# A change to a kernel

A Trainium2 kernel in raw Bass. Each change is traced through the code before it is run; then its result is given, and at the end why.

## The inputs

From the reference program:

~~~python
D_MODEL = 2048
BATCH = 1
SEQ = 512
DEPTH = 1
HEAD_DIM = D_MODEL // 16
N_HEADS_MOBA = 6
N_HEADS_FOX = 6
N_HEADS_MEM = 4
W_MOBA = N_HEADS_MOBA * HEAD_DIM
W_FOX = N_HEADS_FOX * HEAD_DIM
W_MEM = N_HEADS_MEM * HEAD_DIM
MIX_WIDTH = W_MOBA + W_FOX + W_MEM
IN_WIDTH = 4 * W_MOBA + 4 * W_FOX + N_HEADS_FOX + 2 * W_MEM
N_MEM = 256
MOBA_BLOCK = 256
MOBA_TOPK = 3
MOBA_Q_CHUNK = 16
FOX_Q_BLOCK = 128
T5_BUCKETS = 32
T5_MAX_DIST = 128
EPS = 1e-6
NEG = -1e30
kernel_name = "hybrid_moba_fox_memory_parallel_heads"
_drawn_inputs = setup_inputs
def setup_inputs(seed: int = 0) -> dict:
    key = jax.random.key(seed)
    ks = jax.random.split(key, 11)
    f32 = jnp.float32
    x = jax.random.normal(ks[0], (BATCH, SEQ, D_MODEL), f32)
    mem = jax.random.normal(ks[1], (BATCH, N_MEM, D_MODEL), f32)
    w_in = jax.random.normal(ks[2], (DEPTH, D_MODEL, IN_WIDTH), f32) * D_MODEL ** -0.5
    b_forget = 2.0 + 0.5 * jax.random.normal(ks[3], (DEPTH, N_HEADS_FOX), f32)
    w_mem_kv = jax.random.normal(ks[4], (DEPTH, D_MODEL, 2 * W_MEM), f32) * D_MODEL ** -0.5
    w_out = jax.random.normal(ks[5], (DEPTH, MIX_WIDTH, D_MODEL), f32) * MIX_WIDTH ** -0.5
    g_pre = 1.0 + 0.1 * jax.random.normal(ks[6], (DEPTH, D_MODEL), f32)
    g_post = 1.0 + 0.1 * jax.random.normal(ks[7], (DEPTH, D_MODEL), f32)
    g_mem = 1.0 + 0.1 * jax.random.normal(ks[8], (DEPTH, D_MODEL), f32)
    rel_bias = 0.5 * jax.random.normal(ks[9], (N_HEADS_MOBA, T5_BUCKETS), f32)
    return {"x": x, "mem": mem, "w_in": w_in, "b_forget": b_forget, "w_mem_kv": w_mem_kv,
            "w_out": w_out, "g_pre": g_pre, "g_post": g_post, "g_mem": g_mem,
            "rel_bias": rel_bias}
def setup_inputs(seed=0):
    import zlib
    import numpy as np
    out = dict(_drawn_inputs(seed))
    spreads = {}
    factors = {'g_mem': 2.897}
    for name, (base, spread) in spreads.items():
        noise = np.random.default_rng([zlib.crc32(name.encode()), seed]).standard_normal(out[name].shape)
        drawn = base * np.exp(spread * noise) if base else spread * noise
        out[name] = jnp.asarray(drawn.astype(out[name].dtype))
    for name, factor in factors.items():
        out[name] = (out[name] * factor).astype(out[name].dtype)
    return out
~~~

## The kernel

This version passes the check below. Parts that the changes do not touch are left out, as marked.

~~~python
import math
from contextlib import ExitStack
import numpy as np
import concourse.bass as bass
from concourse import mybir
F32 = mybir.dt.float32
F32R = mybir.dt.float32r
BF16 = mybir.dt.bfloat16
ALU = mybir.AluOpType
ACTF = mybir.ActivationFunctionType
AX_X = mybir.AxisListType.X
P = 128
D = 2048
S = 512
T2 = S // 2
KT = D // P
KH = KT // 2
QB = S // P
NMEM = 256
MB = NMEM // P
DH = 128
NA, NB, NM = 6, 6, 4
# ... lines 23 to 39 left out
STRIPS_MEM = 2 * NM
# ... lines 41 to 50 left out
TOK_A, TOK_B, TOK_C, TOK_D, TOK_E, TOK_F, TOK_G = range(7)
R11, R21, R22, R12 = range(4)
WHOLE = {TOK_A: 0, TOK_D: 1, TOK_F: 2}
LATE = {TOK_B: 0, TOK_C: 1, TOK_E: 2, TOK_G: 3}
Y_PART = {TOK_A: (0, 0), TOK_B: (0, 0), TOK_D: (1, 0), TOK_E: (0, 1), TOK_F: (1, 1), TOK_G: (1, 0)}
Y_ORDER = [TOK_A, TOK_D, TOK_B, TOK_C, TOK_E, TOK_G, TOK_F]
LATE_ORDER = [TOK_B, TOK_C, TOK_E, TOK_G]
PIECE_OF = {TOK_A: R11, TOK_D: R12, TOK_G: R22}
SUM_OF = {TOK_B: 0, TOK_C: 1, TOK_E: 2, TOK_F: 3}
SUM_USER = [TOK_B, TOK_C, TOK_E, TOK_F]
DRAM_SUM = {TOK_B: ((1, 0), (1, 1)), TOK_C: (None, (0, 0)), TOK_E: ((0, 0), (1, 0)), TOK_F: (None, (0, 1))}
# ... lines 62 to 73 stand in the diff
def quarters_of(p):
    return [n for n in range(len(SUM_QUARTERS)) if 2 + 3 * n // 4 == p]
def operand(p, i):
# ... lines 77 to 79 left out
OUT_PRODUCTS = [(0, TOK_A), (0, TOK_D), (1, TOK_A)] + [
    (g, i) for g in range(OUT_GROUPS) for i in (TOK_B, TOK_C, TOK_E, TOK_F) + ((TOK_D,) if g else ()) + (TOK_G,)]
STEPS = [(g, i, j) for g, i in OUT_PRODUCTS for j in ((0, 2, 3, 1) if (g, i) == (0, TOK_D) else range(SUBS))]
STEP_OF = {step: n for n, step in enumerate(STEPS)}
# ... lines 84 to 128 left out
def build(nc, x, mem, w_in, b_forget, w_mem_kv, w_out, g_pre, g_post, g_mem, rel_bias, buckets, out):
    ctx = ExitStack()
    with ctx:
# ... lines 132 to 151 left out
        vT, vT_at = place("vT", [P, S], F32)
# ... lines 153 to 171 left out
        stage, _ = place("stage", [P, 4, D], F32, at=ws_at)
        parts_f32, _ = place("parts_f32", [P, 4, KH, 2, T2], F32, at=late_at)
        pT_mem, _ = place("pT_mem", [P, 2, MB, S], F32R, at=pT_at)
        kmv, kmv_at = place("kmv", [P, 4 * NM, NMEM], F32R, at=pT_at + 4 * 2 * MB * S)
        waste, _ = place("waste", [P, D], BF16, at=kmv_at + 4 * 8 * NMEM)
        waste_mem, _ = place("waste_mem", [P, D], BF16, at=kmv_at + 4 * 12 * NMEM)
        rstd_mem, _ = place("rstd_mem", [P, NMEM], F32, at=sm_at)
        rstd_diag, _ = place("rstd_diag", [P, MB, P], F32, at=sm_at + 4 * NMEM)
        k_mem, _ = place("k_mem", [P, NMEM], F32, at=bias_low_at)
        gain_rows, _ = place("gain_rows", [KT, 2, P], F32, at=bias_low_at + 4 * NMEM)
# ... lines 182 to 191 left out
        gpost, _ = place("gpost", [P, D], F32, at=gate_at)
        o_sb = [place("o_sb0", [P, QB, 2, S], F32, at=pT_at)[0], place("o_sb1", [P, QB, 2, S], F32, at=tok_at)[0]]
        xres = [place(f"xres{s}", [P, D], F32, at=at)[0]
                for s, at in enumerate([late_at + 4 * D * n for n in (2, 3, 0, 1)])]
# ... lines 196 to 198 left out
            both = both_parts(i)
            return both[:, :, 0], both[:, :, 1]
        def token_f32(i):
# ... lines 202 to 207 stand in the diff
            return p >= NM
        def merge_count(p, i):
            return 3 * (p - NM) + [TOK_D, TOK_F, TOK_G].index(i) + 1
        def pb(name):
            return ctx.enter_context(nc.psum_tensor(name, [P, S], F32))
        d_ps = [pb("d_ps0"), pb("d_ps1")]
        c_ps = pb("c_ps")
        e_ps = pb("e_ps")
# ... lines 216 to 219 left out
        v_mem_ps = [c_ps, e_ps]
# ... lines 221 to 238 left out
        gain_rows_landed = sem("gain_rows_landed")
        mem_landed = [[sem(f"mem_landed{t}{h}") for h in range(2)] for t in range(MB)]
# ... lines 241 to 257 left out
        used = sem("used")
        mem_free = sem("mem_free")
# ... lines 260 to 266 left out
        late_f32 = sem("late_f32")
# ... lines 268 to 274 left out
        rstd_spread = sem("rstd_spread")
        k_taken = sem("k_taken")
# ... lines 277 to 299 left out
        k_hi = sem("k_hi")
# ... lines 301 to 338 left out
        def token_tile(t):
            return mem[0, P * t:P * (t + 1), :] if t < MB else x[0, P * (t - MB):P * (t - MB + 1), :]
# ... lines 341 to 373 left out
        def product_done(engine, g, i, b):
            if b == 0:
                engine.wait_ge(half_done, OUT_PRODUCTS.index((g, i)) + 1)
            else:
                engine.wait_ge(used, product_end(g, i))
# ... lines 379 to 385 left out
        def _(sp):
            def load_tile(t):
                if t == 4:
                    sp.wait_ge(bank_turned, 8)
                    sp.wait_ge(squares_done, 1)
# ... lines 391 to 401 stand in the diff
                    sp.wait_ge(lo_done, out_operand(STEPS[before - PIECES]) + 1)
                elif before >= MEM_PIECES:
                    p, j = divmod(before - MEM_PIECES, 4)
                    if j == R22:
                        sp.wait_ge(lo_done, operand(p, TOK_G) + 1)
                    else:
                        sp.wait_ge(sum_done, 4 * p + (4 if j == R12 else 3))
                elif before >= 0:
                    sp.wait_ge(lo_done, before + 1)
                sp.dma_start(raw_tile(m).rearrange("p (k n) -> p k n", n=src.shape[-1]), src
                             ).then_inc(raw_landed[m % RAW], 16)
            for t in range(STRIPS_MEM):
# ... lines 414 to 419 left out
                if t == 2:
                    sp.dma_start(relT[0:BUCKETS], rel_bias.rearrange("h b -> b h"),
                                 allow_slow_non_contiguous=True).then_inc(rel_landed, 16)
                    sp.dma_start(hot[:], buckets).then_inc(rel_landed, 16)
                    sp.dma_start(bfor[:], b_forget.rearrange("a h -> h a"),
                                 allow_slow_non_contiguous=True).then_inc(forget_landed, 16)
                    sp.dma_start(wf_raw[:], w_in_v[:, :, COL_F:COL_F + NB]).then_inc(forget_landed, 16)
            def store_y(head):
                sp.wait_ge(y_raw, head.hh + 1)
                sp.dma_start(y_dram[P * head.y_tile:P * (head.y_tile + 1), :], ybuf[:]).then_inc(y_stored, 16)
            def load_bias(head):
                a = head.a
                if a > 0:
                    sp.wait_ge(negmax_ready, head.scores)
# ... lines 434 to 437 left out
                sp.dma_start(bias[:], src).then_inc(bias_landed, 16)
            def copy_quarter(n):
                g, i, j = SUM_QUARTERS[n]
                if n > 1:
                    sp.wait_ge(sum_added, 16 * (n - 1))
                src = sum_dram[g, CHAINED[i]] if i in CHAINED else w_out_block(g, *DRAM_SUM[i][0])
                sp.dma_start(rows_of(sum_dram[g, i], j), rows_of(src, j)).then_inc(sum_copied[n % 2], 16)
            for p in range(PAIRS):
# ... lines 446 to 456 left out
                if p == NM + 1:
                    sp.wait_ge(f_scan, 1)
                    sp.dma_start(negc_dram, fbuf[:, 1, :]).then_inc(negc_stored, 16)
                    sp.wait_ge(negc_stored, 16)
# ... lines 461 to 465 left out
                if p == 0:
                    sp.wait_ge(table_copied, 2)
                    sp.dma_start(table_dram, table[:]).then_inc(table_stored, 16)
                if p == 1:
                    sp.wait_ge(table_stored, 16)
# ... lines 471 to 473 left out
                if p == NM:
                    sp.wait_ge(toep_stored, 16)
            store_y(ABHead(NAB - 2))
            def load_steps(first, end):
                for n in range(first, end):
                    g, i, j = STEPS[n]
                    if i in SUM_OF and j == 0:
                        sp.wait_ge(sum_added, 16 * (SUM_QUARTERS.index((g, i, SUBS - 1)) + 1))
                    load(PIECES + n, rows_of(out_block(g, i), j).rearrange("(e p) n -> p e n", p=P))
            def load_y(i):
                k, t = Y_PART[i]
                sp.wait_ge(used, operand(last_pair, i) + 1)
# ... lines 486 to 488 left out
            sp.wait_ge(y_stored, 16 * (NH - 1))
# ... lines 490 to 501 left out
            def load_x(s):
                sp.dma_start(xres[s][:], x[0, P * s:P * (s + 1), :]).then_inc(xres_landed[s], 16)
            sp.wait_ge(used, product_end(1, TOK_B))
# ... lines 505 to 507 left out
            sp.wait_ge(used, product_end(1, TOK_C))
# ... lines 509 to 511 left out
            for n, s in enumerate((2, 3, 0, 1)):
                for j in range(OCH):
                    sp.wait_ge(final_done, OCH * n + j + 1)
                    sp.dma_start(out[0, P * s:P * (s + 1), S * j:S * (j + 1)], result_tile(s, j)
                                 ).then_inc(out_stored, 16)
            sp.wait_ge(out_stored, 16 * OCH * QB)
        @block.tensor
        def _(pe):
            def three(dst, lhs, rhs, start, stop):
                pe.matmul(dst, lhs[0], rhs[0], start=start, stop=False, skip_group_check=True)
                pe.matmul(dst, lhs[1], rhs[0], start=False, stop=False, skip_group_check=True)
                return pe.matmul(dst, lhs[0], rhs[1], start=False, stop=stop, skip_group_check=True)
# ... lines 524 to 531 stand in the diff
                    for k in range(KH):
# ... lines 533 to 539 stand in the diff
                        between()
            def product(p, i):
                bank = {TOK_B: e_ps, TOK_F: e_ps, TOK_D: c_ps}.get(i, d_ps[p % 2])
                if i == TOK_A and p >= 2:
                    second_taken(pe, p - 2)
                if i == TOK_B and p == 0:
                    pe.wait_ge(v_ready, NM)
                if i == TOK_B and p >= 1:
# ... lines 548 to 574 left out
                last.then_inc(used, 1)
            def turn_tiles(pair, half):
                for b in range(4 * half, 4 * half + 4):
                    n = 8 * pair + b
                    if b % 4 == 0:
                        for i in range(2):
                            if pair == 0:
                                pe.wait_ge(mem_landed[i][half], 16)
# ... lines 583 to 588 left out
                    for j in range(2):
                        kt = 2 * b + j
# ... lines 591 to 594 left out
            def turn_v_mem(m):
                pe.wait_ge(mem_free, NM + m + 1)
                if m > 1:
                    pe.wait_ge(v_ready, m - 1)
                for b in range(MB):
                    last = pe.transpose(v_mem_ps[m % 2][:, P * b:P * (b + 1)], vT[:, P * b:P * (b + 1)], ident[:])
                last.then_inc(v_turned, 1)
# ... lines 602 to 648 left out
            def prob_times_v(head):
                pe.wait_ge(pt_ready, head.pt + (2 if head.memory else 3))
                pe.wait_ge(v_ready, head.v + 1)
                bank = pt_ps[0]
                nb = MB if head.memory else QB
                for hl_v, hl_p in ((0, 0), (1, 0), (0, 1)):
                    for kb in range(nb):
                        first = 0 if head.memory else P * kb
                        if head.memory:
                            v = kmv[:, 2 * NM + 2 * head.m + hl_v, P * kb:P * (kb + 1)]
                        else:
                            v = kv[:, S * (2 + hl_v) + P * kb:S * (2 + hl_v) + P * (kb + 1)]
                        last = pe.matmul(bank[:, first:S], v, pT[:, hl_p, kb, first:S] if not head.memory else
                                         pT_mem[:, hl_p, kb, first:S],
                                         start=(hl_v, hl_p, kb) == (0, 0, 0), stop=(hl_p == 1 and kb == nb - 1),
                                         skip_group_check=True)
                last.then_inc(pv_done, 1)
# ... lines 666 to 671 stand in the diff
            pe.wait_ge(pool_consts, 1)
            for i in range(WARM_UP):
                pe.matmul(mem_ps[i % 4][:], waste[:, 0:P], waste[:, 0:S], start=True, stop=True)
            pe.wait_ge(pool_consts, 4)
            pe.wait_ge(gain_rows_landed, 32)
            for i in range(2):
                pe.transpose(d_ps[0][:, KT * i:KT * (i + 1)], gain_rows[:, i], ident[0:KT, 0:KT]
                             ).then_inc(gain_turned, 1)
# ... lines 680 to 698 stand in the diff
                if t > NM:
                    turn_v_mem(t - 1 - NM)
            pe.wait_ge(bank_taken, TURNS - 3)
            pe.wait_ge(wf_ready, 1)
            def forget_gates(which, i, cols, first=False, final=False):
                halves = token_operand(i)
                for k in range(KH):
                    for h in range(2):
                        last = pe.matmul(f_ps[0:38, cols], wf[:, which, k], halves[h][:, k], start=first and k + h == 0,
                                         stop=final and k == KH - 1 and h == 1, skip_group_check=True)
# ... lines 709 to 717 stand in the diff
                head = head_before(p)
                if head is None:
                    return
# ... lines 721 to 730 stand in the diff
                        scores(head, (0, 1))
                    if i == 4:
# ... lines 733 to 743 left out
            for p in range(PAIRS):
                for i in range(PRODUCTS):
                    product(p, i)
                    if p == 0 and i == TOK_D:
                        pe.wait_ge(late_ready, LATE_ORDER.index(TOK_E) + 1)
                        forget_gates(2, TOK_E, slice(T2, S), final=True).then_inc(f_done, 1)
                    attention(p, i)
            def out_passes(g, i, j, b, bank):
                w = out_slot((g, i, j)).rearrange("p h (e n) -> p h e n", e=2)
                hi, lo = token_operand(i)
                cols = slice(P * b, P * (b + 1))
# ... lines 755 to 780 left out
            for n, (g, i, j) in enumerate(STEPS):
                bank = {TOK_D: out_c, TOK_B: out_e, TOK_F: out_e}.get(i, out_d[g])
# ... lines 783 to 792 left out
                if n == 1:
                    for b in range(2):
                        before_block(g, i, b)
                        for k in range(2):
# ... lines 797 to 799 left out
                            if b == 1:
                                last.then_inc(used, 1)
# ... lines 802 to 814 left out
                last.then_inc(used, 1)
# ... lines 816 to 834 left out
        def _(act):
            def hi(n, dst, src):
                act.activation(dst, src, ACTF.Copy).then_inc(hi_done, 1)
            def hi_mem(n):
                act.wait_ge(raw_landed[n % RAW], 16 * (n // RAW + 1))
                if n >= RING:
                    act.wait_ge(used, n - RING + 1)
                hi(n, ring[:, n % RING, 0], raw_tile(n))
# ... lines 843 to 866 left out
            def squares(t):
                if t >= MB:
                    act.wait_ge(stage_landed[t - MB], 16)
                    act.wait_ge(squares_done, t - 1)
                act.activation(waste[:], stage[:, t % 4], ACTF.Square, accum_out=sq[:, t:t + 1]
                               ).then_inc(squares_done, 1)
            def root(count, col, n=1, source=squares_done):
                act.wait_ge(source, count)
                act.activation(stat[:, 1, col:col + n], sq[:, col:col + n], ACTF.Sqrt, scale=1.0 / D, bias=eps[:]
                               ).then_inc(root_done, 1)
            def hi_memory(b0, b1):
                for b in range(b0, b1):
                    act.wait_ge(bank_turned, b + 1)
                    for j in range(2):
                        kt = 2 * b + j
                        last = act.activation(mem_tile(0, kt), turn_ps(0, b)[:, T2 * j:T2 * (j + 1)],
                                              ACTF.Copy, scale=gains[:, 0, kt:kt + 1])
                    last.then_inc(bank_hi, 1)
            def take_tokens(pair, half):
                for b in range(4 * half, 4 * half + 4):
                    act.wait_ge(bank_turned, 8 * pair + b + 1)
                    for j in range(2):
                        kt = 2 * b + j
# ... lines 890 to 903 left out
            def hi_late(i):
                if i == TOK_B:
                    act.wait_ge(used, MEM_PIECES)
                    act.wait_ge(bank_taken, TURNS)
                if i == TOK_G:
                    act.wait_ge(late_f32, 1)
                act.activation(late[:, LATE[i], :, 0], token_f32(i), ACTF.Copy).then_inc(late_hi, 1)
            def take_product(p, i):
                if i in (TOK_A, TOK_B, TOK_C):
                    act.wait_ge(used, operand(p, i) + 1)
                cols = slice(0, S if packed(p) else T2)
                parts = slice(0, 2 if packed(p) else 1)
                if i == TOK_A:
                    if p > 0:
                        first_taken(act, p - 1, 0)
                    act.activation(c_ps[:, cols], d_ps[p % 2][:, cols], ACTF.Copy, scale=-1.0).then_inc(c_seeded, 1)
                if i == TOK_B:
                    if p > 0:
                        late_half_taken(p - 1)
                    act.activation(five[:, parts], halves(e_ps)[:, parts], ACTF.Copy, scale=-1.0).then_inc(five_taken, 1)
                if i == TOK_C:
# ... lines 925 to 928 left out
                    act.activation(one_six[:, parts], halves(d_ps[p % 2])[:, parts], ACTF.Copy).then_inc(six_taken, 1)
# ... lines 930 to 934 left out
            def low_half(p, i):
                act.wait_ge(used, operand(p, i) + 1)
# ... lines 937 to 940 left out
                bank = {TOK_D: c_ps, TOK_F: e_ps, TOK_G: d_ps[p % 2]}[i]
                act.activation(one_six[:, int(i == TOK_F)], bank[:, T2:S], ACTF.Copy).then_inc(low_taken, 1)
            def first_strip(p, i):
                half, bank = (0, c_ps) if i == TOK_D else (1, e_ps)
                cols = slice(T2 * half, T2 * (half + 1))
# ... lines 946 to 949 left out
                else:
                    act.wait_ge(used, operand(p, i) + 1)
# ... lines 952 to 954 left out
                act.activation(q[:, 0, cols], bank[:, 0:T2], ACTF.Copy, scale=SCALE).then_inc(q_hi, 1)
            def second_strip(p, i):
                late = i == TOK_E
                cols = slice(T2, S) if late else slice(0, T2)
# ... lines 959 to 961 left out
                else:
                    if packed(p):
                        act.wait_ge(merged, merge_count(p, TOK_G))
                    else:
                        act.wait_ge(used, operand(p, i) + 1)
                    src = d_ps[p % 2][:, 0:T2]
                if p >= NM and (p - NM) % 2 == 0:
                    if late:
                        act.wait_ge(scores_done, ABHead((p - NM) // 2).scores)
                    act.activation(kv[:, cols], src, ACTF.Copy).then_inc(k_hi, 1)
# ... lines 972 to 975 left out
                act.activation(gate[:, cols], src, ACTF.Tanh, scale=0.5).then_inc(gate_tanh, 1)
            def hi_v(count, dst, src):
                act.wait_ge(v_turned, count + 1)
                act.activation(dst, src, ACTF.Copy).then_inc(v_hi, 1)
            def hi_v_mem(m):
                hi_v(m, kmv[:, 2 * NM + 2 * m], v_mem_ps[m % 2][:, 0:NMEM])
            def exps(head, i):
                act.wait_ge(negmax_ready, head.scores + i + 1)
                if head.memory:
# ... lines 985 to 988 left out
                    for qb in (2 * i, 2 * i + 1):
                        cols = slice(NMEM * (qb % 2), NMEM * (qb % 2 + 1))
# ... lines 991 to 997 left out
            def normalise(head, pair):
                act.wait_ge(rinv_ready, 2 * head.hh + pair + 1)
                for qb in (2 * pair, 2 * pair + 1):
                    if head.memory:
                        part_ = prob[:, pair, NMEM * (qb % 2):NMEM * (qb % 2 + 1)]
                    else:
                        part_ = prob[:, qb % 2, 0:P * (qb + 1)]
                    act.activation(part_, part_, ACTF.Copy, scale=rinv[:, qb:qb + 1]).then_inc(prob_ready, 1)
            def hi_pt(head, g):
                act.wait_ge(pt_turned, head.pt + g + 1)
                for src, kbs, qs in turned(g, head.memory):
                    last = act.activation(turned_p(head.memory)[:, 0, kbs, qs],
# ... lines 1010 to 1058 stand in the diff
                    act.activation(wf[:, 0, :, 0:NB], wf_raw[:, 0:KH], ACTF.Copy, scale=-1.0)
# ... lines 1060 to 1069 stand in the diff
                if i in (TOK_D, TOK_F, TOK_G) and packed(p):
                    low_half(p, i)
                if i in (TOK_D, TOK_F):
# ... lines 1073 to 1075 left out
            def after_operand(p, i):
# ... lines 1077 to 1082 left out
                if p == 0 and i == TOK_E:
                    act.wait_ge(f_done, 1)
                    act.activation(fbuf[:, 1], f_ps[32:32 + NB, :], ACTF.Copy).then_inc(f_low, 1)
                if p == 0 and i == TOK_G:
                    act.wait_ge(f_neg, 1)
                    act.activation(fbuf[:, 1], fbuf[:, 2], ACTF.Exp).then_inc(f_exp, 1)
                head = head_before(p)
                if head is not None and head.memory:
                    if i == 1:
                        exps(head, 0)
                        exps(head, 1)
# ... lines 1094 to 1100 stand in the diff
                    if i == 2:
                        exps(head, 0)
                        exps(head, 1)
# ... lines 1104 to 1139 left out
            def square(g, i, b):
# ... lines 1141 to 1153 left out
                act.activation(waste_o[:], src, ACTF.Square, accum_out=part[:, s, n:n + 1]).then_inc(part_done, 1)
            def out_taken(g, i):
                if i == TOK_A:
# ... lines 1157 to 1160 left out
                    for b in range(2):
                        product_done(act, g, i, b)
                        act.activation(out_c[b][:], out_d[g][b][:], ACTF.Copy, scale=-1.0).then_inc(out_seeded, 1)
                if i == TOK_B:
# ... lines 1165 to 1168 left out
                    for b in range(2):
                        product_done(act, g, i, b)
                        act.activation(out_five[:, b], out_e[b][:], ACTF.Copy, scale=-1.0).then_inc(out_five_taken, 1)
                if i == TOK_C:
                    if g > 0:
                        act.wait_ge(out_less_six, 2 * g)
                    for b in range(2):
                        product_done(act, g, i, b)
                        act.activation(out_six[:, b], out_d[g][b][:], ACTF.Copy).then_inc(out_six_taken, 1)
# ... lines 1178 to 1223 left out
        def _(dve):
            steps = [0]
            def chain(ins):
                steps[0] += 1
                ins.then_inc(stat_step, 1)
                dve.wait_ge(stat_step, steps[0])
            def minus(dst, a_, hi_):
                return dve.tensor_tensor(dst, a_, hi_.bitcast(F32), ALU.subtract)
            def lo_mem(n):
                dve.wait_ge(hi_done, n + 1)
                minus(ring[:, n % RING, 1], raw_tile(n), ring[:, n % RING, 0]).then_inc(lo_done, 1)
            def add_weights(p, i):
                if i not in SUM_OF:
                    return
                s = SUM_OF[i]
                for j in {0: (R21, R22), 1: (R11,), 2: (R11, R21), 3: (R12,)}[s]:
                    m = piece(p, j)
                    dve.wait_ge(raw_landed[m % RAW], 16 * (m // RAW + 1))
                before = 4 * p + s - SUMS
                if before >= 0:
                    dve.wait_ge(lo_done, operand(before // 4, SUM_USER[before % 4]) + 1)
                if s == 1:
                    dve.wait_ge(sum_done, 4 * p + 1)
                elif s == 3:
                    dve.wait_ge(sum_done, 4 * p + 2)
                elif s == 0 and p > 0:
                    dve.wait_ge(sum_done, 4 * p)
                one, two = {0: (raw_tile(piece(p, R21)), raw_tile(piece(p, R22))),
                            1: (sum_tile(p, 0), raw_tile(piece(p, R11))),
                            2: (raw_tile(piece(p, R11)), raw_tile(piece(p, R21))),
                            3: (sum_tile(p, 1), raw_tile(piece(p, R12)))}[s]
                dve.tensor_tensor(sum_tile(p, s), one, two, ALU.add).then_inc(sum_done, 1)
            def lo_operand(p, i):
                n = operand(p, i)
                dve.wait_ge(hi_done, n + 1)
                src = sum_tile(p, SUM_OF[i]) if i in SUM_OF else raw_tile(piece(p, PIECE_OF[i]))
                minus(ring[:, n % RING, 1], src, ring[:, n % RING, 0]).then_inc(lo_done, 1)
            def lo_out(step):
                dve.wait_ge(hi_done, out_operand(step) + 1)
                slot = out_slot(step)
                minus(slot[:, 1], raw_tile(out_piece(step)), slot[:, 0]).then_inc(lo_done, 1)
            def rstd(count, col, meanwhile=lambda: None, n=1):
                c = slice(col, col + n)
                dve.tensor_scalar(stat[:, 0, c], sq[:, c], 1.0 / D, EPS, ALU.mult, ALU.add)
                meanwhile()
                dve.wait_ge(root_done, count)
                chain(dve.reciprocal(stat[:, 2, c], stat[:, 1, c]))
                if n == 1:
                    chain(dve.scalar_tensor_tensor(out=stat[:, 3, c], in0=stat[:, 2, c], scalar=stat[:, 2, c],
                                                   in1=stat[:, 0, c], op0=ALU.mult, op1=ALU.mult))
                else:
                    chain(dve.tensor_tensor(stat[:, 3, c], stat[:, 2, c], stat[:, 2, c], ALU.mult))
                    chain(dve.tensor_tensor(stat[:, 3, c], stat[:, 3, c], stat[:, 0, c], ALU.mult))
                chain(dve.tensor_scalar(stat[:, 3, c], stat[:, 3, c], -0.5, 1.5, ALU.mult, ALU.add))
                chain(dve.tensor_tensor(stat[:, 4, c], stat[:, 2, c], stat[:, 3, c], ALU.mult))
            def scale_tile(t):
                dve.wait_ge(squares_done, t)
                rstd(t, t)
                one = stage[:, t % 4]
                dve.tensor_scalar(one, one, stat[:, 4, t:t + 1], None, ALU.mult).then_inc(tile_scaled, 1)
            def lo_memory(b0, b1):
                for b in range(b0, b1):
                    dve.wait_ge(bank_hi, b + 1)
                    for j in range(2):
                        kt = 2 * b + j
                        last = dve.scalar_tensor_tensor(
                            out=mem_tile(1, kt), in0=turn_ps(0, b)[:, T2 * j:T2 * (j + 1)],
                            scalar=gains[:, 0, kt:kt + 1], in1=mem_tile(0, kt).bitcast(F32),
                            op0=ALU.mult, op1=ALU.subtract)
                    last.then_inc(bank_taken, 1)
            def take_tokens(pair, half):
# ... lines 1295 to 1300 stand in the diff
                        k = kt % KH
                        src = turn_ps(pair, b)[:, T2 * j:T2 * (j + 1)]
                        g, g_neg = gains[:, 1, kt:kt + 1], gains_neg[:, kt:kt + 1]
                        def scaled(dst, by, other, op):
                            return dve.scalar_tensor_tensor(out=dst, in0=src, scalar=by, in1=other, op0=ALU.mult, op1=op)
                        if (pair, half) != (2, 0):
                            i, by = {(1, 0): (TOK_A, g_neg), (1, 1): (TOK_D, g), (2, 1): (TOK_F, g)}[(pair, half)]
                            last = scaled(tok[:, WHOLE[i], k, 1], by, tok[:, WHOLE[i], k, 0].bitcast(F32), ALU.subtract)
# ... lines 1309 to 1314 left out
            def lo_late(i):
                dve.wait_ge(late_hi, LATE_ORDER.index(i) + 1)
                minus(late[:, LATE[i], :, 1], token_f32(i), late[:, LATE[i], :, 0]).then_inc(late_ready, 1)
            def gated(head):
# ... lines 1319 to 1322 left out
                bank = pt_ps[0]
                dve.scalar_tensor_tensor(out=ybuf[:], in0=bank[:], scalar=0.5, in1=gate[:], op0=ALU.mult,
                                         op1=ALU.mult).then_inc(y_raw, 1)
            def take_product(p, i):
# ... lines 1327 to 1332 left out
                if i == TOK_E:
                    dve.wait_ge(used, operand(p, i) + 1)
# ... lines 1335 to 1340 left out
            def merge(p, i):
                dve.wait_ge(low_taken, merge_count(p, i))
                bank = {TOK_D: c_ps, TOK_F: e_ps, TOK_G: d_ps[p % 2]}[i]
# ... lines 1344 to 1351 left out
            def first_strip(p, i):
# ... lines 1353 to 1355 left out
                half, bank = (0, c_ps) if i == TOK_D else (1, e_ps)
                cols = slice(T2 * half, T2 * (half + 1))
                dve.wait_ge(q_hi, 2 * head.hh + half + 1)
                dve.scalar_tensor_tensor(out=q[:, 1, cols], in0=bank[:, 0:T2], scalar=SCALE, in1=q[:, 0, cols].bitcast(F32),
                                         op0=ALU.mult, op1=ALU.subtract).then_inc(q_ready, 1)
            def second_strip(p, i):
                late = i == TOK_E
                cols = slice(T2, S) if late else slice(0, T2)
                low_cols = slice(S + cols.start, S + cols.stop)
                src = five[:, 0] if late else d_ps[p % 2][:, 0:T2]
                if p >= NM and (p - NM) % 2 == 0:
                    head = ABHead((p - NM) // 2)
                    count = 2 * head.a + (1 if late else 2)
                    dve.wait_ge(k_hi, NM + count)
                    minus(kv[:, low_cols], src, kv[:, cols]).then_inc(k_ready, 1)
# ... lines 1371 to 1374 left out
                dve.scalar_tensor_tensor(out=gate[:, cols], in0=gate[:, cols], scalar=1.0, in1=src, op0=ALU.add,
                                         op1=ALU.mult).then_inc(gate_ready, 1)
            def copy_v_mem(t):
# ... lines 1378 to 1384 stand in the diff
            def lo_v_mem(m):
                lo_v(m, kmv[:, 2 * NM + 2 * m + 1], v_mem_ps[m % 2][:, 0:NMEM], kmv[:, 2 * NM + 2 * m])
            def row_max(head, i):
                dve.wait_ge(scores_done, head.scores + i + 1)
                if head.memory:
                    two = slice(2 * i, 2 * i + 2)
# ... lines 1391 to 1393 left out
                    dve.tensor_scalar(negmax[:, two], rowmax[:, two], -1.0, None, ALU.mult).then_inc(negmax_ready, 1)
# ... lines 1395 to 1411 left out
            def lo_pt(head, g):
                dve.wait_ge(pt_hi, head.pt + g + 1)
                for src, kbs, qs in turned(g, head.memory):
                    last = minus(turned_p(head.memory)[:, 1, kbs, qs], turned_bank(g, head.memory)[:, src].rearrange(
                        "p (k t) -> p k t", k=kbs.stop - kbs.start), turned_p(head.memory)[:, 0, kbs, qs])
                last.then_inc(pt_ready, 1)
            dve.memset(relT[BUCKETS:BUCKETS + 1, :], 1.0).then_inc(mask_row_ready, 1)
            dve.wait_ge(gain_turned, 2)
# ... lines 1420 to 1471 stand in the diff
                    dve.wait_ge(forget_landed, 32)
                    dve.tensor_tensor(wf_sum[:], wf_raw[:, 0:KH], wf_raw[:, KH:KT], ALU.add).then_inc(wf_cleared, 1)
                if t == 5:
                    dve.wait_ge(wf_hi, 1)
                    dve.wait_ge(wf_cleared, 2)
                    dve.scalar_tensor_tensor(out=wf[:, 0, :, 32:32 + NB], in0=wf_raw[:, 0:KH], scalar=-1.0,
                                             in1=wf[:, 0, :, 0:NB].bitcast(F32), op0=ALU.mult, op1=ALU.subtract)
                    minus(wf[:, 1, :, 32:32 + NB], wf_raw[:, KH:KT], wf[:, 1, :, 0:NB])
# ... lines 1480 to 1491 stand in the diff
                last = len(SERIES) + 3
                if n > last:
                    return
                dve.wait_ge(f_series, n + 1)
                if n == 0:
                    dve.tensor_tensor(e, e, p, ALU.mult).then_inc(f_series, 1)
                elif n == 1:
                    dve.tensor_tensor(s2, e, e, ALU.mult).then_inc(f_series, 1)
                elif n == 2:
                    dve.tensor_scalar(p, s2, SERIES[0], None, ALU.mult).then_inc(f_series, 1)
# ... lines 1502 to 1507 left out
                else:
                    dve.wait_ge(f_pool, 4)
                    dve.tensor_tensor(z, p, z, ALU.subtract).then_inc(f_parts, 1)
# ... lines 1511 to 1521 left out
            def after_operand(p, i):
# ... lines 1523 to 1545 left out
                if head is not None and head.memory:
                    if i == 0:
                        row_max(head, 0)
                        row_max(head, 1)
# ... lines 1550 to 1556 stand in the diff
                        gated(head)
                elif head is not None and p == head.pair_g:
                    if i == 1:
# ... lines 1560 to 1587 left out
            def add_y(i, one, two, op):
                dve.tensor_tensor(token_f32(i), token_f32(one), token_f32(two), op).then_inc(y_sum, 1)
            def last_gated():
                dve.wait_ge(pv_done, NH)
                dve.wait_ge(gate_ready, 2 * NH)
                dve.wait_ge(used, OPERANDS)
# ... lines 1594 to 1597 left out
            def y_work(n):
# ... lines 1599 to 1607 left out
                if n == 6:
                    dve.wait_ge(y_landed[TOK_B], 16)
# ... lines 1610 to 1616 left out
                if n == 9:
                    dve.wait_ge(y_sum, 2)
                    lo_y(TOK_B, 5).then_inc(y_ready, 1)
# ... lines 1620 to 1622 left out
                if n == 11:
                    dve.wait_ge(y_sum, 3)
                    lo_y(TOK_C, 6).then_inc(y_ready, 1)
# ... lines 1626 to 1633 left out
            def gain(g, i, b):
# ... lines 1635 to 1641 left out
                dve.tensor_tensor(o, src, gpost[:, S * n:S * (n + 1)], ALU.mult).then_inc(o_gained, 1)
# ... lines 1643 to 1695 left out
        def _(pool):
# ... lines 1697 to 1707 left out
            def chain(ins):
                steps[0] += 1
                ins.then_inc(f_pool, 1)
                pool.wait_ge(f_pool, steps[0])
# ... lines 1712 to 1759 left out
~~~

## The check

Each version is built for the chip and then run in the instruction-level simulator with its race detector on. The run must end, and the outputs must be finite and agree with the reference within bounds. A version can fail by a data race, a semaphore race, a deadlock, NaN or inf, wrong values, a read of memory that it has not written, or a refusal by the build. The simulator fills memory that was never written with NaN and refuses most reads of bytes that still belong to an earlier tile. The race detector takes semaphore waits and drains, with what follows from them, as order. Queue order serves between TensorE's matmuls and transposes, except in the row-tile case below; on another engine it does not order a compute instruction's write after an earlier compute instruction's read, whatever the distance. It also counts as data races, when nothing orders them, two engines on one PSUM bank and 32-partition quadrant, reads included; two matmuls from different row tiles of one tiling mode into one bank and quadrant; and two Pool instructions in which different Q7 cores both read or both write the same 16 partitions, the cores being counted from each operand's start partition. A wait on an engine's compute instruction covers its earlier compute instructions. Most reads of SBUF or PSUM bytes last written under another tensor's name are refused, padding included.

## Change 1, to the kernel above

~~~diff
--- before.py
+++ after.py
@@ -62,12 +62,14 @@
 CHAINED = {TOK_C: TOK_B, TOK_F: TOK_C}
 SUM_QUARTERS = [(g, i, j) for i in (TOK_B, TOK_E, TOK_C, TOK_F) for g in (0, 1) for j in range(4)]
 LOAD_DURING = {1: 2, 2: 3, 3: 4, 4: 5}
-SQUARE_DURING = {0: 2, 1: 3, 2: 4, 3: 5}
-SCALE_DURING = {1: 2, 2: 3, 3: 4, 4: 5}
+SQUARE_DURING = LOAD_DURING
+SCALE_DURING = LOAD_DURING
+KEYS_DURING = {2: (0,), 3: (1, 2), 4: (3,)}
 TURN_DURING = {3: (1, 0), 4: (1, 1), 5: (2, 0), 6: (2, 1)}
 TURNS = 8 * TILES // 2
 WARM_UP = 12
-KEEP_WARM = 14
+KEEP_WARM = 4
+BETWEEN_HALVES = 10
 SERIES = [1.0 / (2 * k + 1) for k in range(8, 0, -1)]
 LOW_AT = [P * i * (i + 1) // 2 for i in range(QB - 1)]
 MASK_PARTS = QB + QB - 2
@@ -202,6 +204,9 @@
             return parts_f32[:, LATE[i], :, 1] if i in LATE else whole_f32[:, WHOLE[i], :, 1]
         def mem_tile(part, kt):
             return late[:, 2 * part + kt // KH, kt % KH, 0]
+        def mem_strip(t):
+            bank = (d_ps + [e_ps])[t] if t < 3 else d_ps[(t - 3) % 2]
+            return bank[:, 0:NMEM]
         def halves(bank):
             return bank[:].rearrange("p (h t) -> p h t", h=2)
         def packed(p):
@@ -391,11 +396,10 @@
                 if t == 5:
                     sp.wait_ge(mem_squared, 1)
                 sp.dma_start(stage[:, t % 4], token_tile(t)).then_inc(stage_landed[t - MB], 16)
-            for i, g in enumerate((g_mem, g_pre)):
-                sp.dma_start(gain_rows[:, i], g.rearrange("a (k p) -> (a k) p", p=P)).then_inc(gain_rows_landed, 16)
             def load_memory(half):
                 cols = slice(D // 2 * half, D // 2 * (half + 1))
-                sp.dma_start(stage[:, 1, cols], token_tile(1)[:, cols]).then_inc(mem_landed[1][half], 16)
+                for i in range(MB):
+                    sp.dma_start(stage[:, i, cols], token_tile(i)[:, cols]).then_inc(mem_landed[i][half], 16)
             def load(m, src):
                 before = m - RAW
                 if before >= PIECES:
@@ -524,8 +528,8 @@
             def weights(n):
                 return ring[:, n % RING].rearrange("p h (k m) -> p h k m", m=P)
             def strip(t, between):
-                if t >= 2:
-                    pe.wait_ge(mem_free, t - 1)
+                if t >= 3:
+                    pe.wait_ge(mem_free, t - 2 if t < 5 else t - 1)
                 for half in range(2):
                     pe.wait_ge(lo_done, 2 * t + half + 1)
                     w = weights(2 * t + half)
@@ -533,7 +537,7 @@
                         kt = KH * half + k
                         if t == 0 and k % 2 == 0:
                             pe.wait_ge(bank_taken, kt // 2 + 1)
-                        last = three(d_ps[t % 2][:, 0:NMEM], (w[:, 0, k], w[:, 1, k]), (mem_tile(0, kt), mem_tile(1, kt)),
+                        last = three(mem_strip(t), (w[:, 0, k], w[:, 1, k]), (mem_tile(0, kt), mem_tile(1, kt)),
                                      kt == 0, kt == KT - 1)
                     last.then_inc(used, 1)
                     if half == 0:
@@ -666,6 +670,7 @@
             def make_tables():
                 pe.wait_ge(mask_row_ready, 1)
                 pe.wait_ge(rel_landed, 32)
+                pe.wait_ge(mem_free, 3)
                 for bank, lo_, hi_ in table_banks:
                     pe.matmul(bank[0:NA, 0:hi_ - lo_], relT[:], hot[:, lo_:hi_], start=True, stop=True
                               ).then_inc(table_made, 1)
@@ -680,19 +685,21 @@
             for i in range(KEEP_WARM):
                 pe.matmul(mem_ps[i % 4][:], waste[:, 0:P], waste[:, 0:S], start=True, stop=True)
             turn_tiles(0, 0)
+            for i in range(BETWEEN_HALVES):
+                pe.matmul(v_mem_ps[i % 2][:], waste[:, 0:P], waste[:, 0:S], start=True, stop=True)
             turn_tiles(0, 1)
             def spread_rstd():
                 pe.wait_ge(diag_ready, MB)
                 pe.matmul(c_ps[:, 0:NMEM], ones[:], rstd_diag[:], start=True, stop=True).then_inc(rstd_spread, 1)
             def between(t):
-                if t == 1:
+                if t == 2:
                     spread_rstd()
                 if t in TURN_DURING:
                     turn_tiles(*TURN_DURING[t])
             pe.wait_ge(gain_copied, 1)
             for t in range(STRIPS_MEM):
                 strip(t, lambda: between(t))
-                if t == 3:
+                if t == 4:
                     make_tables()
                 if t == NM + 1:
                     pe.wait_ge(table_copied, 2)
@@ -709,9 +716,9 @@
                 return last
             forget_gates(0, TOK_A, slice(0, T2), first=True)
             forget_gates(1, TOK_D, slice(0, T2))
-            turn_v_mem(NM - 1)
             pe.wait_ge(bank_taken, TURNS)
             forget_gates(3, TOK_F, slice(T2, S))
+            turn_v_mem(NM - 1)
             pe.wait_ge(v_ready, NM - 1)
             pe.matmul(c_ps[:], tok[:, 0, 0, 0, 0:P], tok[:, 0, 0], start=True, stop=True)
             def attention(p, i):
@@ -721,10 +728,10 @@
                 if head.memory:
                     if i == 0:
                         scores(head, range(QB))
-                    if i == 4:
+                    if i == 3:
                         turn_probs(head, 0)
                         turn_probs(head, 1)
-                    if i == 6:
+                    if i == 5:
                         prob_times_v(head)
                 elif p == head.pair_g:
                     if i == 1:
@@ -1010,49 +1017,51 @@
                                           turned_bank(g, head.memory)[:, src].rearrange(
                                               "p (k t) -> p k t", k=kbs.stop - kbs.start), ACTF.Copy)
                 last.then_inc(pt_hi, 1)
-            for half in range(2):
-                cols = slice(D // 2 * half, D // 2 * (half + 1))
-                act.dma_start(stage[:, 0, cols], token_tile(0)[:, cols]).then_inc(mem_landed[0][half], 16)
+            for i, g in enumerate((g_mem, g_pre)):
+                act.dma_start(gain_rows[:, i], g.rearrange("a (k p) -> (a k) p", p=P)).then_inc(gain_rows_landed, 16)
             act.wait_ge(pool_consts, 2)
             act.activation(stat[:, 1, 0:1], eps[:], ACTF.Sqrt)
             act.wait_ge(gain_copied, 1)
             hi_memory(0, 2)
             hi_mem(0)
-            hi_memory(2, 4)
+            hi_memory(2, 6)
             hi_mem(1)
-            hi_memory(4, 8)
+            hi_memory(6, 8)
             for t in range(STRIPS_MEM):
                 def hi_next(half):
                     if t + 1 < STRIPS_MEM:
                         hi_mem(2 * (t + 1) + half)
                     else:
                         hi_operand(0, half)
-                if t != 1:
-                    hi_next(0)
+                hi_next(0)
+                if t == 1:
+                    for half in range(2):
+                        act.wait_ge(mem_landed[0][half], 16)
+                    squares(0)
+                if t == STRIPS_MEM - 1:
+                    hi_v_mem(1)
+                    hi_v_mem(2)
+                    hi_late(TOK_B)
                 hi_next(1)
-                if 1 <= t <= NM:
-                    act.wait_ge(mem_free, t)
-                    act.activation(kmv[:, 2 * (t - 1)], k_mem[:], ACTF.Copy).then_inc(k_hi, 1)
                 if t == NM + 1:
                     for i, (bank, lo_, hi_) in enumerate(table_banks):
                         act.wait_ge(table_made, i + 1)
                         act.activation(table[:, lo_:hi_], bank[0:NA, 0:hi_ - lo_], ACTF.Copy).then_inc(table_copied, 1)
-                if t == 0:
-                    for half in range(2):
-                        act.wait_ge(mem_landed[0][half], 16)
-                    squares(0)
+                if t == 1:
                     act.wait_ge(mem_squared, 1)
                     root(1, 0, MB)
-                    hi_mem(4)
-                if t >= 6:
-                    hi_v_mem(t - 6)
+                if t == 6:
+                    hi_v_mem(0)
+                if t in SQUARE_DURING:
+                    squares(SQUARE_DURING[t])
+                    root(SQUARE_DURING[t], SQUARE_DURING[t])
+                for m in KEYS_DURING.get(t, ()):
+                    act.wait_ge(mem_free, m + 1)
+                    act.activation(kmv[:, 2 * m], k_mem[:], ACTF.Copy).then_inc(k_hi, 1)
                 if t in TURN_DURING:
                     if t == 3:
                         act.wait_ge(gain_negated, 1)
                     take_tokens(*TURN_DURING[t])
-                if t in SQUARE_DURING:
-                    squares(SQUARE_DURING[t])
-                    root(SQUARE_DURING[t], SQUARE_DURING[t])
                 if t == 5:
                     act.wait_ge(forget_landed, 32)
                     act.wait_ge(wf_cleared, 2)
@@ -1060,10 +1069,8 @@
                     act.activation(wf[:, 1, :, 0:NB], wf_raw[:, KH:KT], ACTF.Copy)
                     act.activation(wf[:, 2, :, 0:NB], wf_raw[:, 0:KH], ACTF.Copy)
                     act.activation(wf[:, 3, :, 0:NB], wf_sum[:], ACTF.Copy).then_inc(wf_hi, 1)
-            hi_late(TOK_B)
-            hi_v_mem(2)
+            hi_v_mem(3)
             hi_operand(0, 2)
-            hi_v_mem(3)
             hi_late(TOK_C)
             def before_operand(p, i):
                 take_product(p, i)
@@ -1094,7 +1101,7 @@
                     if i == 2:
                         normalise(head, 0)
                         normalise(head, 1)
-                    if i == 4:
+                    if i == 3:
                         hi_pt(head, 0)
                         hi_pt(head, 1)
                 elif head is not None and p == head.pair_g:
@@ -1295,6 +1302,7 @@
                 for b in range(4 * half, 4 * half + 4):
                     if (pair, half) == (2, 1) and b == 4 * half + 2:
                         copy_v_mem(STRIPS_MEM - 2)
+                        lo_v_mem(1)
                     dve.wait_ge(bank_hi, 8 * pair + b + 1)
                     for j in range(2):
                         kt = 2 * b + j
@@ -1378,7 +1386,7 @@
                 dve.wait_ge(used, 2 * t + 2)
                 if t > NM:
                     dve.wait_ge(v_turned, t - NM)
-                dve.tensor_tensor(vT[:, 0:NMEM], d_ps[t % 2][:, 0:NMEM], rstd_mem[:], ALU.mult).then_inc(mem_free, 1)
+                dve.tensor_tensor(vT[:, 0:NMEM], mem_strip(t), rstd_mem[:], ALU.mult).then_inc(mem_free, 1)
             def lo_v(count, lo_, src, hi_):
                 dve.wait_ge(v_hi, count + 1)
                 minus(lo_, src, hi_).then_inc(v_ready, 1)
@@ -1420,52 +1428,53 @@
             dve.tensor_copy(gains[:].rearrange("p g k -> p (g k)"), d_ps[0][:, 0:2 * KT]).then_inc(gain_copied, 1)
             lo_memory(0, 2)
             lo_mem(0)
-            lo_memory(2, 4)
+            lo_memory(2, 6)
             lo_mem(1)
-            lo_memory(4, 8)
+            lo_memory(6, 8)
             dve.wait_ge(gain_copied, 1)
             dve.tensor_scalar(gains_neg[:], gains[:, 1], -1.0, None, ALU.mult).then_inc(gain_negated, 1)
             def lo_next(t, half):
-                if t + 1 < STRIPS_MEM:
-                    lo_mem(2 * (t + 1) + half)
-                else:
-                    add_weights(0, half + 1)
-                    lo_operand(0, half)
-            for t in range(STRIPS_MEM):
-                if t > 0:
-                    lo_next(t, 0)
+                lo_mem(2 * (t + 1) + half)
+            def take_keys(m):
+                dve.wait_ge(used, 2 * m + 2)
+                if m > 0:
+                    dve.wait_ge(k_taken, m)
+                dve.tensor_tensor(k_mem[:], mem_strip(m), rstd_mem[:], ALU.mult).then_inc(mem_free, 1)
+            def lo_keys(m):
+                dve.wait_ge(k_hi, m + 1)
+                minus(kmv[:, 2 * m + 1], k_mem[:], kmv[:, 2 * m]).then_inc(k_taken, 1)
+            for t in range(STRIPS_MEM - 1):
+                keys = KEYS_DURING.get(t, ())
+                lo_next(t, 0)
                 if t == 1:
-                    dve.wait_ge(rstd_spread, 1)
-                    chain(dve.tensor_copy(rstd_mem[:], c_ps[:, 0:NMEM]))
-                if 1 <= t <= NM:
-                    dve.wait_ge(used, 2 * t)
-                    if t > 1:
-                        dve.wait_ge(k_taken, t - 1)
-                    dve.tensor_tensor(k_mem[:], d_ps[(t - 1) % 2][:, 0:NMEM], rstd_mem[:], ALU.mult
-                                      ).then_inc(mem_free, 1)
-                if t in SCALE_DURING:
-                    scale_tile(SCALE_DURING[t])
-                if NM < t < STRIPS_MEM - 1:
-                    copy_v_mem(t - 1)
-                if t > 0:
-                    lo_next(t, 1)
-                if 1 <= t <= NM:
-                    dve.wait_ge(k_hi, t)
-                    minus(kmv[:, 2 * (t - 1) + 1], k_mem[:], kmv[:, 2 * (t - 1)]).then_inc(k_taken, 1)
-                if t >= 6:
-                    lo_v_mem(t - 6)
-                if t == 0:
-                    lo_next(t, 0)
                     for half in range(2):
                         dve.wait_ge(mem_landed[1][half], 16)
                     dve.tensor_tensor_reduce(waste_mem[:], stage[:, 1], stage[:, 1], 1.0, 0.0, ALU.mult, ALU.add,
                                              sq[:, 1:2]).then_inc(mem_squared, 1)
                     dve.wait_ge(mem_squared, 1)
                     dve.wait_ge(squares_done, 1)
-                    rstd(1, 0, lambda: lo_next(0, 1), MB)
+                    rstd(1, 0, lambda: lo_next(1, 1), MB)
                     for i in range(MB):
                         dve.tensor_scalar(rstd_diag[:, i], ident[:], stat[:, 4, i:i + 1], None, ALU.mult
                                           ).then_inc(diag_ready, 1)
+                if t == 2:
+                    dve.wait_ge(rstd_spread, 1)
+                    chain(dve.tensor_copy(rstd_mem[:], c_ps[:, 0:NMEM]))
+                if keys:
+                    take_keys(keys[0])
+                if t in SCALE_DURING:
+                    scale_tile(SCALE_DURING[t])
+                if t > NM:
+                    copy_v_mem(t - 1)
+                if t != 1:
+                    lo_next(t, 1)
+                if keys:
+                    lo_keys(keys[0])
+                for m in keys[1:]:
+                    take_keys(m)
+                    lo_keys(m)
+                if t == 6:
+                    lo_v_mem(0)
                 if t in TURN_DURING:
                     take_tokens(*TURN_DURING[t])
                 if t == 4:
@@ -1480,12 +1489,16 @@
                     minus(wf[:, 2, :, 32:32 + NB], wf_raw[:, 0:KH], wf[:, 2, :, 0:NB])
                     minus(wf[:, 3, :, 32:32 + NB], wf_sum[:], wf[:, 3, :, 0:NB]).then_inc(wf_ready, 1)
             copy_v_mem(STRIPS_MEM - 1)
+            lo_v_mem(2)
+            add_weights(0, 1)
+            lo_operand(0, 0)
             dve.wait_ge(bank_taken, TURNS)
             lo_late(TOK_B)
-            lo_v_mem(2)
+            lo_operand(0, 1)
+            lo_v_mem(3)
+            add_weights(0, 2)
+            dve.tensor_tensor(token_f32(TOK_G), token_f32(TOK_G), token_f32(TOK_C), ALU.subtract).then_inc(late_f32, 1)
             lo_operand(0, 2)
-            dve.tensor_tensor(token_f32(TOK_G), token_f32(TOK_G), token_f32(TOK_C), ALU.subtract).then_inc(late_f32, 1)
-            lo_v_mem(3)
             lo_late(TOK_C)
             def forget_series(n):
                 z, e, s2, p = fbuf[:, 0], fbuf[:, 1], fbuf[:, 2], fbuf[:, 3]
@@ -1550,7 +1563,7 @@
                     if i == 2:
                         invert(head, 0)
                         invert(head, 1)
-                    if i == 4:
+                    if i == 3:
                         lo_pt(head, 0)
                         lo_pt(head, 1)
                     if i == 6:
~~~

### Trace

1. Hunks in order.
- Constants: SQUARE_DURING and SCALE_DURING become {1:2, 2:3, 3:4, 4:5}. KEYS_DURING is {2:(0,), 3:(1,2), 4:(3,)}. KEEP_WARM is 4, BETWEEN_HALVES is 10.
- `mem_strip(t)`: strips 0 to 7 use d0, d1, e, d0, d1, d0, d1, d0.
- SP: both memory tiles load on SP, the gain rows on ACT.
- PE: new `mem_free` waits, `make_tables` after strip 4, ten dummy matmuls into c_ps and e_ps, `spread_rstd` in strip 2, `turn_v_mem(3)` after the TOK_F gates, memory-head `turn_probs` at 3 and PV at 5.
- ACT: conversions regrouped, `squares(0)` at t=1, keys by table, V conversions and `hi_late(TOK_B)` moved.
- DVE: `take_keys`/`lo_keys`, V low parts moved (one inside `take_tokens`), first operands reordered, `lo_pt` at 3.

2. DMAs. `gain_rows_landed` still gets two increments of 16 and PE waits for 32. `mem_landed[i][half]` gets one DMA each; PE, ACT (tile 0) and DVE (tile 1) wait for 16. The Trainium skill's DMA page says only the full 16 means that all data landed, so one semaphore per part is sound.

3. Do the new dummies destroy pending data? They write v_mem_ps = c_ps, e_ps, before any strip, spread or table. Gain transposes are in d_ps[0]. The warm-up uses four `mem_ps` banks; the definition of `turn_ps` is left out, so whether it avoids c and e is not printed. They read `waste`, which ACT next writes in `squares(0)`. ACT has by then passed `hi_memory(6, 8)`, which waits for bank_turned 8, an increment of later PE instructions. That write is ordered.

4. Strip banks.
- Strip 3 rewrites d0 and waits mem_free 1, key 0's read.
- Strip 4 rewrites d1: 2, key 1's read.
- Strip 5 rewrites d0, last holding strip 3 (key 3): t-1 = 4.
- Strip 6 rewrites d1, holding strip 4: 5, from `copy_v_mem(4)`.
- Strip 7 rewrites d0, holding strip 5: 6.

Each value is exact. Product (0,A) on d0 follows `turn_v_mem(3)`, which waits mem_free 8, so strip 7 was copied.

5. e_ps and c_ps. Strip 2 is read by `take_keys(2)`, giving mem_free 3. `make_tables` waits for 3, which also follows DVE's copy of c_ps into rstd_mem. `turn_v_mem(0)` and `(1)` come after table_copied 2. The banks of the tables are left out, but these waits cover c and e. After strip 3 the d banks held live strips in the old code, so the tables were not there.

6. Start-up cycle? ACT: hi_memory(0,2), hi_mem(0), hi_memory(2,6). DVE: lo_memory(0,2), lo_mem(0), lo_memory(2,6). The turned banks free one at a time as both advance, and hi_mem(0) is ahead of the second group on ACT. No wait points backwards.

7. t=0: pieces 2 and 3. t=1 on ACT: hi_mem(4), squares(0), hi_mem(5), wait mem_squared 1, root, squares(2), root(2). On DVE: lo_mem(4), the reduction (mem_squared 1), wait squares_done 1, then `rstd` runs lo_mem(5) before root_done 1. hi_mem(5) precedes ACT's wait on mem_squared, and DVE signals mem_squared before it needs hi_done 6. The loop stays open. Then diag_ready 2, and scale_tile(2) waits squares_done 2 and root_done 2, both from ACT's t=1. PE's spread in strip 2 needs only diag_ready.

8. Keys, middle trip t=3. DVE: lo_mem(8), take_keys(1) with used 4 and k_taken 1, scale_tile(4), lo_mem(9), lo_keys(1) with k_hi 2, take_keys(2) with used 6 and k_taken 2, lo_keys(2) with k_hi 3. ACT: pieces, squares(4), key 1 on mem_free 2, key 2 on mem_free 3. Is k_mem overwritten while ACT reads it? Each take follows a lo_keys that waited for k_hi, and a wait on k_taken orders DVE's own read. At t=4 key 3 needs used 8 and k_taken 3; k_hi ends at 4, as `NM + count` expects.

9. waste and kmv. waste is kmv rows 8 to 11, waste_mem rows 12 to 15. The last square is squares(5) at t=4; DVE's scale_tile(5) waits for it, then copy_v_mem(4) raises mem_free to 5, PE turns, and hi_v_mem(0) at t=6 waits v_turned 1. hi_v_mem(2) writes row 12 after ACT waited for mem_squared. Squares among themselves wait squares_done t-1, with counts 1 to 5 matching.

10. New wait inside take_tokens(2,1): before b=6 DVE runs copy_v_mem(6) (used 14, v_turned 2), then lo_v_mem(1), waiting v_hi 2. ACT gives that at t=7, after its own take_tokens(2,1) and hi_operand(0,0). Does ACT need DVE's banks 6 or 7 first? Its printed wait is bank_turned; lines 890 to 903 are left out. PE turns those banks within strip 6, and the four before them were taken at t=5. Operand 0 is TOK_A, a raw piece with no sum. PE's turn_v_mem(1) needs mem_free 6, from copy_v_mem(5) earlier at DVE's t=6. No cycle appears.

11. Tail. ACT at t=7 then needs v_turned 3: strip 7 (mem_free 6, lo_done 16) and turn_v_mem(2) (mem_free 7, v_ready 1), all already produced. hi_late(TOK_B) waits used 16 and bank_taken TURNS, which DVE reaches after v_hi 2; DVE next needs v_hi 3, already issued ahead of hi_late. hi_operand(0,1) needs the first sum, which DVE makes before waiting on late_hi. lo_operand(0,1), then lo_v_mem(3) needs v_turned 4: mem_free 8, v_ready 2. hi_operand(0,2) waits for add_weights(0,2), behind nothing of its own. hi_late(B) overwrites memory tokens in late[:,0,:,0] only after used 16. G minus C precedes lo_late(C).

12. Final c_ps dummy waits v_ready 3, covering V 2 in c_ps; product B on e_ps waits v_ready 4, covering V 3.

13. Attention. PE turns after product 3; ACT's normalise and DVE's invert at step 2 need at most product 2 for their take. hi_pt and lo_pt at 3 feed PV at 5; `gated` stays at 6 on pv_done. Rewriting pT_mem follows pt_turned, issued after the previous PV. The relative order of every pair is kept.

14. The riskiest new access is strip 2 in e_ps beside tables and V transposes; `pe.wait_ge(mem_free, 3)` closes it. The riskiest new wait is lo_v_mem(1) inside take_tokens, which has its producer ahead. The residual doubt is in the omitted bank lists. The forecast is a pass.

Verdict before the run: it passes the check (chance of passing: 83 in 100).

### Result

The version passed the check. It also gave the right result on a Trainium2 chip.

## Why change 1 passed

A near version failed with a data race:

~~~text
PsumBankConflict: PSUM bank conflict (core 0): DVE READ(d_ps0) and the earlier PE WRITE(d_ps0) both use PSUM bank 0, partitions 0-31, and nothing orders them: the earlier instruction is PE instruction #205 and engine DVE is only synchronized with PE instructions through #181.
Prior Instruction I-905 :  PE Matmult out=[dt.float32@d_ps0_set+256:[[512, 128], [1, 256]]] in=[dt.float32r@late_50_set+15872:[[16384, 128], [1, 256]], dt.float32r@ring_52_set+4992:[[6144, 128], [1, 128]]] start_tensor_calc=False stop_tensor_calc=True tile_size=(128, 128) tile_position=(0, 0)  update:S[used]++1
[cut]
~~~

From that version to this one (the hunks that bear on the fault; 5 others are left out):

~~~diff
--- before.py
+++ after.py
@@ -206,6 +206,6 @@
             return late[:, 2 * part + kt // KH, kt % KH, 0]
         def mem_strip(t):
-            half = t // 2 % 2
-            return d_ps[t % 2][:, NMEM * half:NMEM * (half + 1)]
+            bank = (d_ps + [e_ps])[t] if t < 3 else d_ps[(t - 3) % 2]
+            return bank[:, 0:NMEM]
         def halves(bank):
             return bank[:].rearrange("p (h t) -> p h t", h=2)
@@ -529,6 +529,6 @@
                 return ring[:, n % RING].rearrange("p h (k m) -> p h k m", m=P)
             def strip(t, between):
-                if t >= 4:
-                    pe.wait_ge(mem_free, t - 3)
+                if t >= 3:
+                    pe.wait_ge(mem_free, t - 2 if t < 5 else t - 1)
                 for half in range(2):
                     pe.wait_ge(lo_done, 2 * t + half + 1)
~~~

The easiest place to break is DVE reading a finished strip while PE fills a later one. Here `mem_strip` puts strips 0, 1 and 2 in d_ps[0], d_ps[1] and e_ps. Strip 3 is the first to return to d_ps[0], and `pe.wait_ge(mem_free, t - 2 if t < 5 else t - 1)` makes it wait for 1, the increment of `take_keys(0)`. Strips 4 to 7 wait for 2, 4, 5 and 6, each the read of the strip that last held the bank. e_ps is held by `pe.wait_ge(mem_free, 3)` before the tables.

The near version packed two strips into one bank by column halves and let strips 2 and 3 start with no `mem_free` wait. Its message shows a PE write at d_ps0+256 that increments `used`. Counting TensorE work (12 + 2 + 4 + 32 + 10, then three strips of 48, plus the rstd matmul; the 32 takes four transposes per turned bank, whose lines are left out) gives 205, strip 2's last matmul; the rstd matmul is 181, matching "only synchronized with PE instructions through #181". The DVE read is therefore very likely `take_keys(0)`, on columns 0 to 255 of that bank. Disjoint columns do not help: the check's text and the message count bank and 32-partition quadrant, and the Trainium skill's PSUM page says such a pair collides on the chip.

The trace in hindsight. Step 4 decided it: it matched every reuse of d_ps[0] and d_ps[1] with a `mem_free` value, and the values 1, 2, 4, 5 and 6 recount correctly. Step 5 did the same for e_ps. Step 14 ranked e_ps beside the tables as the riskiest access, while the near run broke on d_ps0, which step 4 had covered. Steps 3, 5, 10 and 11 leaned on left-out lines: the `turn_ps` and `mem_ps` banks, `table_banks`, the body of ACT's `take_tokens`, and `hi_operand`. The pass settles these for the simulator's run, including the new `lo_v_mem(1)` wait inside `take_tokens`, which does not deadlock; the reported chip run gave the right result as well.

To carry over. When matmul strips are rotated over PSUM banks and their reader is moved later, match each strip's wait with the read of the strip last held in the same bank, counting by bank and quadrant, since separate column halves protect nothing.
